# A change to a kernel

A Trainium2 kernel in Tile for eight cores. Each change is traced through the code before it is run; then its result is given, and at the end why.

## The reference

~~~python
import jax, jax.numpy as jnp
from jax import lax
import numpy as np
D_MODEL = 1024
BATCH = 1
SEQ = 512
DEPTH = 2
DEC_BATCH = 1
DEC_SEQ = 1024
PAST_LEN = 128
CONV_WIDTH = D_MODEL // 2
CONV_GROUPS = 8
CONV_K = 31
FOURIER_WIDTH = D_MODEL // 2
FOURIER_GROUPS = 4
FOURIER_GROUP_DIM = FOURIER_WIDTH // FOURIER_GROUPS
SHORT_WIDTH = D_MODEL
SHORT_GROUPS = 16
SHORT_K = 3
EPS = 1e-6
N_EVEN = (DEPTH + 1) // 2
N_ODD = DEPTH // 2
IN_EVEN = 2 * CONV_WIDTH + FOURIER_WIDTH + CONV_WIDTH + FOURIER_WIDTH
IN_ODD = 4 * SHORT_WIDTH
MIX_EVEN = CONV_WIDTH + FOURIER_WIDTH
kernel_name = "hybrid_conformer_fnet_shortconv_encoder"
def rms_norm(x, g):
    xf = x.astype(jnp.float32)
    y = xf * lax.rsqrt(jnp.mean(xf * xf, axis=-1, keepdims=True) + EPS)
    return (y * g.astype(jnp.float32)).astype(x.dtype)
def layer_norm(x, g, b):
    xf = x.astype(jnp.float32)
    mu = jnp.mean(xf, axis=-1, keepdims=True)
    xc = xf - mu
    var = jnp.mean(xc * xc, axis=-1, keepdims=True)
    y = xc * lax.rsqrt(var + EPS) * g.astype(jnp.float32) + b.astype(jnp.float32)
    return y.astype(x.dtype)
def depthwise_conv_centred(x, w, b):
    k, c = w.shape
    pad = (k - 1) // 2
    y = lax.conv_general_dilated(
        x, w[:, None, :].astype(x.dtype),
        window_strides=(1,), padding=[(pad, pad)],
        dimension_numbers=("NWC", "WIO", "NWC"),
        feature_group_count=c)
    return y + b.astype(x.dtype)
def even_layer(x, g_norm, w_in, conv_w, conv_b, ln_g, ln_b, w_four, w_out):
    h = rms_norm(x, g_norm)
    p = h @ w_in
    a_val, a_glu, f_in, a_z, f_z = jnp.split(
        p, [CONV_WIDTH, 2 * CONV_WIDTH, 2 * CONV_WIDTH + FOURIER_WIDTH,
            3 * CONV_WIDTH + FOURIER_WIDTH], axis=-1)
    a = a_val * jax.nn.sigmoid(a_glu)
    a = depthwise_conv_centred(a, conv_w, conv_b)
    a = jax.nn.silu(layer_norm(a, ln_g, ln_b))
    a = a * jax.nn.silu(a_z)
    nb, s, _ = f_in.shape
    fg = f_in.reshape(nb, s, FOURIER_GROUPS, FOURIER_GROUP_DIM)
    fr = jnp.fft.fft2(fg.astype(jnp.float32), axes=(1, 3), norm="ortho").real.astype(x.dtype)
    f = jnp.einsum("bsgc,gcd->bsgd", fr, w_four).reshape(nb, s, FOURIER_WIDTH)
    f = f * jax.nn.silu(f_z)
    y = jnp.concatenate([a, f], axis=-1) @ w_out
    return x + y
def odd_layer(x, g_norm, w_in, conv_w, conv_b, w_out):
    h = rms_norm(x, g_norm)
    p = h @ w_in
    u, bg, cg, z = jnp.split(p, 4, axis=-1)
    v = depthwise_conv_centred(cg * u, conv_w, conv_b)
    y = (bg * v) * jax.nn.silu(z)
    return x + y @ w_out
def trunk(x, ev_norm, ev_w_in, ev_conv_w, ev_conv_b, ev_ln_g, ev_ln_b, ev_w_four, ev_w_out,
          od_norm, od_w_in, od_conv_w, od_conv_b, od_w_out, final_norm):
    for i in range(DEPTH):
        j = i // 2
        if i % 2 == 0:
            x = even_layer(x, ev_norm[j], ev_w_in[j], ev_conv_w[j], ev_conv_b[j],
                           ev_ln_g[j], ev_ln_b[j], ev_w_four[j], ev_w_out[j])
        else:
            x = odd_layer(x, od_norm[j], od_w_in[j], od_conv_w[j], od_conv_b[j], od_w_out[j])
    return rms_norm(x, final_norm)
def setup_float32(seed: int = 0) -> dict:
    key = jax.random.key(0)
    ks = jax.random.split(key, 20)
    f32 = jnp.float32
    nrm = lambda k, shape, scale: jax.random.normal(k, shape, f32) * scale
    return {
        "x_prompt": nrm(ks[0], (BATCH, SEQ, D_MODEL), 1.0),
        "x_sample": nrm(ks[1], (DEC_BATCH, DEC_SEQ, D_MODEL), 1.0),
        "ev_norm": 1.0 + nrm(ks[2], (N_EVEN, D_MODEL), 0.02),
        "ev_w_in": nrm(ks[3], (N_EVEN, D_MODEL, IN_EVEN), D_MODEL ** -0.5),
        "ev_conv_w": nrm(ks[4], (N_EVEN, CONV_K, CONV_WIDTH), CONV_K ** -0.5),
        "ev_conv_b": nrm(ks[5], (N_EVEN, CONV_WIDTH), 0.02),
        "ev_ln_g": 1.0 + nrm(ks[6], (N_EVEN, CONV_WIDTH), 0.02),
        "ev_ln_b": nrm(ks[7], (N_EVEN, CONV_WIDTH), 0.02),
        "ev_w_four": nrm(ks[8], (N_EVEN, FOURIER_GROUPS, FOURIER_GROUP_DIM, FOURIER_GROUP_DIM), FOURIER_GROUP_DIM ** -0.5),
        "ev_w_out": nrm(ks[9], (N_EVEN, MIX_EVEN, D_MODEL), MIX_EVEN ** -0.5),
        "od_norm": 1.0 + nrm(ks[10], (N_ODD, D_MODEL), 0.02),
        "od_w_in": nrm(ks[11], (N_ODD, D_MODEL, IN_ODD), D_MODEL ** -0.5),
        "od_conv_w": nrm(ks[12], (N_ODD, SHORT_K, SHORT_WIDTH), SHORT_K ** -0.5),
        "od_conv_b": nrm(ks[13], (N_ODD, SHORT_WIDTH), 0.02),
        "od_w_out": nrm(ks[14], (N_ODD, SHORT_WIDTH, D_MODEL), SHORT_WIDTH ** -0.5),
        "final_norm": 1.0 + nrm(ks[15], (D_MODEL,), 0.02),
    }
def reference_float32(x_prompt, x_sample, ev_norm, ev_w_in, ev_conv_w, ev_conv_b, ev_ln_g, ev_ln_b,
              ev_w_four, ev_w_out, od_norm, od_w_in, od_conv_w, od_conv_b, od_w_out, final_norm):
    y_prompt = trunk(x_prompt, ev_norm, ev_w_in, ev_conv_w, ev_conv_b, ev_ln_g, ev_ln_b,
                     ev_w_four, ev_w_out, od_norm, od_w_in, od_conv_w, od_conv_b, od_w_out, final_norm)
    y_sample = trunk(x_sample, ev_norm, ev_w_in, ev_conv_w, ev_conv_b, ev_ln_g, ev_ln_b,
                     ev_w_four, ev_w_out, od_norm, od_w_in, od_conv_w, od_conv_b, od_w_out, final_norm)
    return (y_prompt, y_sample)
_drawn_inputs = setup_float32
def setup_float32(seed=0):
    import zlib
    import numpy as np
    out = dict(_drawn_inputs(seed))
    spreads = {}
    factors = {'ev_norm': 3.976,
     'ev_conv_b': 4.745,
     'ev_ln_g': 7.57,
     'ev_ln_b': 8.0,
     'od_norm': 3.038,
     'od_conv_b': 24.499,
     'final_norm': 8.178}
    for name, (base, spread) in spreads.items():
        noise = np.random.default_rng([zlib.crc32(name.encode()), seed]).standard_normal(out[name].shape)
        drawn = base * np.exp(spread * noise) if base else spread * noise
        out[name] = __import__('jax').numpy.asarray(drawn.astype(out[name].dtype))
    for name, factor in factors.items():
        out[name] = (out[name] * factor).astype(out[name].dtype)
    return out
def setup_inputs():
    return {k: jnp.asarray(v).astype(jnp.bfloat16) for k, v in setup_float32(0).items()}
def reference(**inputs):
    out = reference_float32(**{k: v.astype(jnp.float32) for k, v in inputs.items()})
    return jax.tree.map(lambda v: v.astype(jnp.bfloat16), out)
~~~

## The kernel

This version passes the check below.

~~~python
import numpy as np
import ml_dtypes
from concourse import mybir
import concourse.bass as bass
from concourse.libnrt import get_dma_mask_from_physical, PhysicalAddress, logical_to_physical_core_id
BF = mybir.dt.bfloat16
F32 = mybir.dt.float32
ACT = mybir.ActivationFunctionType
ALU = mybir.AluOpType
BFN = ml_dtypes.bfloat16
def input_shard_spec():
    return {}
def _consts():
    ident = np.eye(128)
    stack = np.concatenate([np.eye(64), np.eye(64)], 0)
    c = np.arange(128)
    ang = 2 * np.pi * np.outer(c, c) / 128
    s128 = 1 / np.sqrt(128.0)
    sel = np.zeros((128, 68))
    sel[np.r_[31:97, 127, 0], np.arange(68)] = 1
    small = np.concatenate([ident, stack, np.cos(ang) * s128, np.sin(ang) * s128, sel], 1).astype(BFN)
    i = np.arange(128)
    cs = np.zeros((128, 2, 4, 2, 256))
    cp = np.zeros((128, 4, 2, 128))
    for R in range(4):
        for par in range(2):
            k = 2 * np.arange(256) + par
            th = 2 * np.pi * np.outer(128 * R + i, k) / 1024
            cs[:, 0, R, par] = np.cos(th) / 32
            cs[:, 1, R, par] = -np.sin(th) / 32
            k = 2 * np.arange(128) + par
            th = 2 * np.pi * np.outer(64 * R + i[:64], k) / 512
            cp[:64, R, par] = np.cos(th) / np.sqrt(512.0)
            cp[64:, R, par] = -np.sin(th) / np.sqrt(512.0)
    big = np.concatenate([cs.reshape(128, -1), cp.reshape(128, -1)], 1).astype(BFN)
    sgn = np.where(i % 2 == 0, 1.0, -1.0).astype(np.float32)[:, None]
    mask = np.ones((8, 128, 1), np.float32)
    mask[0, 16:32] = 0
    mask[7, 96:112] = 0
    mask[0, 112:128] = 0
    mask[7, 0:16] = 0
    zero = np.zeros((1, 512), BFN)
    mask2 = mask[:, np.r_[31:97, 127, 0]].reshape(544, 1)
    pair = np.tile(np.eye(32), (4, 4)).astype(np.float32)
    return small, big, sgn, mask.reshape(1024, 1), pair, zero, mask2
def _routes(arm):
    base = arm.logical - arm.logical % 8
    out = []
    for d in range(8):
        ph = logical_to_physical_core_id(base + d)
        pa = PhysicalAddress.from_phys(ph, node_id=arm.pa.node_id)
        mask = get_dma_mask_from_physical(int(arm) % 128, ph)
        out.append((d, pa, [e for e in range(16) if (mask >> e) & 1]))
    return out
def _two_each(arm):
    routes = sorted(_routes(arm), key=lambda r: len(r[2]))
    used, out = set(), []
    for d, pa, eng in routes:
        pick = [e for e in eng if e not in used][:2]
        used |= set(pick)
        out.append((d, pa, sum(1 << e for e in pick)))
    return out
def kernel(tc, ins, outs):
    nc = tc.nc
    small_np, big_np, sgn_np, mask_np, pair_np, zero_np, mask2_np = _consts()
    c_small = nc.inline_tensor(small_np, name="c_small")
    c_big = nc.inline_tensor(big_np, name="c_big")
    c_sgn = nc.inline_tensor(sgn_np, name="c_sgn")
    c_mask = nc.inline_tensor(mask_np, name="c_mask")
    c_zero = nc.inline_tensor(zero_np, name="c_zero")
    c_mask2 = nc.inline_tensor(mask2_np, name="c_mask2")
    c_pair = nc.inline_tensor(pair_np, name="c_pair")
    pid = nc.partition_id()
    prv = (pid + 7) & 7
    nxt = (pid + 1) & 7
    xp, xs = ins["x_prompt"][0], ins["x_sample"][0]
    w_in3 = ins["ev_w_in"][0].rearrange("(k p) c -> p k c", p=128)
    wo3 = ins["ev_w_out"][0].rearrange("(k p) c -> p k c", p=128)
    od3 = ins["od_w_in"][0].rearrange("(k p) c -> p k c", p=128)
    odo3 = ins["od_w_out"][0].rearrange("(k p) c -> p k c", p=128)
    V, S, G, PE = nc.vector, nc.scalar, nc.gpsimd, nc.tensor
    with tc.sbuf_pool(name="sb", bufs=1) as sb, tc.psum_pool(name="psp", bufs=1) as pp:
        def T(shape, dt, name, tag=None, bufs=1):
            if tag is None:
                return sb.tile(shape, dt, name=name)
            return sb.tile(shape, dt, name=name, tag=tag, bufs=bufs)
        def PS(name="ps"):
            return pp.tile([128, 512], F32, name=name, tag="ps", bufs=6)
        def TP(name="tp"):
            return pp.tile([128, 1024], BF, name=name, tag="tp", bufs=2)
        def wload(dst, src, n, step):
            for c in range(0, n, step):
                nc.sync.dma_start(out=dst[:, :, c:c + step], in_=src[:, :, c:c + step])
        nh = T([128, 2], F32, "nh")
        V.memset(nh[:], -0.5)
        warm = T([128, 1], F32, "warm")
        S.activation(warm[:], nh[:, 0:1], ACT.Silu)
        cw = T([16, 8, 2, 64], BF, "cw")
        csm = T([128, 192], BF, "csm")
        csm2 = T([128, 324], BF, "csm2")
        G.dma_start(out=csm[:], in_=c_small[:, 0:192])
        rowa = T([8, 128], BF, "rowa")
        G.dma_start(out=rowa[:], in_=ins["ev_norm"][0].rearrange("(t c) -> t c", c=128))
        cwv = ins["ev_conv_w"][0][0:30].rearrange("(j s) (q c) -> s j q c", s=2, c=64)
        G.dma_start(out=cw[0:15, :, 0], in_=cwv[0])
        G.dma_start(out=cw[0:15, :, 1], in_=cwv[1])
        G.dma_start(out=cw[15:16, :, 0], in_=ins["ev_conv_w"][0][30:31].rearrange("j (q c) -> j q c", c=64))
        G.dma_start(out=cw[15:16, :, 1], in_=c_zero[:, :].rearrange("j (q c) -> j q c", c=64))
        x1 = T([128, 1024], BF, "x1")
        x2 = T([128, 1024], BF, "x2")
        mask = T([128, 1], F32, "mask")
        nc.sync.dma_start(out=x1[:], in_=xs[bass.ds(pid * 128, 128), :])
        S.dma_start(out=x2[32:96], in_=xp[bass.ds(pid * 64, 64), :])
        nc.sync.dma_start(out=x2[0:16], in_=xs[bass.ds(nxt * 128, 16), :])
        S.dma_start(out=x2[16:32], in_=xp[bass.ds(prv * 64 + 48, 16), :])
        nc.sync.dma_start(out=x2[96:112], in_=xp[bass.ds(nxt * 64, 16), :])
        S.dma_start(out=x2[112:128], in_=xs[bass.ds(prv * 128 + 112, 16), :])
        rows = T([52, 128], BF, "rows")
        late = [G.dma_start(out=rows[a:b], in_=v) for a, b, v in (
            (0, 8, ins["od_norm"][0].rearrange("(t c) -> t c", c=128)),
            (8, 12, ins["ev_ln_g"][0].rearrange("(t c) -> t c", c=128)),
            (12, 16, ins["ev_ln_b"][0].rearrange("(t c) -> t c", c=128)),
            (16, 24, ins["od_conv_b"][0].rearrange("(t c) -> t c", c=128)),
            (48, 52, ins["ev_conv_b"][0].rearrange("(t c) -> t c", c=128)),
            (24, 48, ins["od_conv_w"][0].rearrange("k (t c) -> (k t) c", c=128)))]
        nc.sync.dma_start(out=mask[:], in_=c_mask[bass.ds(pid * 128, 128), :])
        ident, stack = csm[:, 0:128], csm[:, 128:192]
        c128 = csm2[:, 0:256]
        sel = csm2[:, 256:324]
        wf = T([128, 4, 128], BF, "wf")
        wi_f = T([128, 8, 512], BF, "wi_f", tag="wi_f")
        nc.sync.dma_start(out=wi_f[:, :, 0:256], in_=w_in3[:, :, 1024:1280])
        S.dma_start(out=csm2[:], in_=c_small[:, 192:516])
        nc.sync.dma_start(out=wf[:], in_=ins["ev_w_four"][0].rearrange("g c d -> c g d"))
        nc.sync.dma_start(out=wi_f[:, :, 256:512], in_=w_in3[:, :, 1280:1536])
        mask2 = T([68, 1], F32, "mask2")
        nc.sync.dma_start(out=mask2[:], in_=c_mask2[bass.ds(pid * 68, 68), :])
        sgn = T([128, 1], F32, "sgn")
        nc.sync.dma_start(out=sgn[:], in_=c_sgn[:, :])
        wi_a = T([128, 8, 1024], BF, "wi_a", tag="wi_a")
        for h in range(2):
            for t in range(2):
                o = 512 * t + 256 * h
                nc.sync.dma_start(out=wi_a[:, :, o:o + 256], in_=w_in3[:, :, o:o + 256])
        cbig = T([128, 4096 + 1024], BF, "cbig", tag="cbig")
        c_s = cbig[:, 0:4096].rearrange("p (t r e m) -> p t r e m", t=2, r=4, e=2)
        c_p = cbig[:, 4096:5120].rearrange("p (r e m) -> p r e m", r=4, e=2)
        wi_z = T([128, 8, 1024], BF, "wi_z", tag="wi_z")
        wo = T([128, 8, 1024], BF, "wo", tag="wo")
        wod = [T([128, 4, 8, 256], BF, f"wod{j}") for j in range(3)]
        gfin = T([128, 1024], BF, "gfin")
        pair = T([128, 128], F32, "pair")
        nc.sync.dma_start(out=gfin[:], in_=ins["final_norm"][:].partition_broadcast(128))
        nc.sync.dma_start(out=pair[:], in_=c_pair[:, :])
        gP2 = T([128, 256], BF, "gfin2")
        for c in range(4):
            nc.sync.dma_start(out=gP2[32 * c:32 * c + 32],
                              in_=ins["final_norm"][256 * c:256 * c + 256].partition_broadcast(32))
        ones = T([128, 128], BF, "ones")
        V.memset(ones[:], 1.0)
        hT = T([128, 8, 256], BF, "hT", tag="hT")
        hT68 = T([128, 8, 68], BF, "hT68")
        y68 = T([128, 8, 68], BF, "y68")
        y128 = T([128, 8, 128], BF, "y128")
        ysend = T([128, 8, 192], BF, "ysend")
        yrecv = T([128, 8, 192], BF, "yrecv")
        fsend = T([128, 514 + 258], BF, "fsend")
        frecv = T([128, 4, 196], BF, "frecv")
        V.memset(fsend[:], 0.0)
        def order(inst, after):
            tc.add_manual_dep(inst.ins, after.ins.name,
                              mybir.DependencyInfo(mybir.DependencyClass.NoSync, mybir.DependencyReason.DATA),
                              reason="order")
        vlast = [None]
        def rstd_of(ss, scale, name, n=1, rows=128, after=None):
            v = T([rows, n], F32, name + "v")
            r = T([rows, n], F32, name + "r")
            i = vlast[0] = V.tensor_scalar(v[:], ss, scale, 1e-6, op0=ALU.mult, op1=ALU.add)
            if after is not None:
                order(i, after)
            G.tensor_tensor(out=r[:], in0=v[:], in1=nh[0:rows, 0:n], op=ALU.pow)
            return r
        def wT_diag(after):
            wT = T([128, 8, 16], BF, "wT")
            wTf = T([128, 8, 16], F32, "wTf")
            tp = TP()
            for q in range(8):
                order(PE.transpose(tp[:, 16 * q:16 * q + 16], cw[:, q].rearrange("p s c -> p (s c)"),
                                   ident[0:16, 0:16]), last_t)
            i = V.tensor_scalar(wT[:].rearrange("p q j -> p (q j)"), tp[:, 0:128], 0.5, None, op0=ALU.mult)
            order(i, after)
            V.tensor_copy(wTf[:, 6:8], wT[:, 6:8])
            diag = T([128, 8, 16, 64], BF, "diag", tag="diag")
            return wT, wTf, diag
        def diag_q(q, after):
            insts = []
            if q >= 6:
                for j in range(16):
                    insts.append(S.activation(diag[:, q, j], stack, ACT.Copy, scale=wTf[:, q, j:j + 1]))
            else:
                eng = G if q in (3, 4, 5) else V
                for j in (0, 8):
                    insts.append(eng.tensor_tensor(
                        out=diag[:, q, j:j + 8], in0=stack.unsqueeze(1).broadcast_to([128, 8, 64]),
                        in1=wT[:, q, j:j + 8].unsqueeze(2).broadcast_to([128, 8, 64]), op=ALU.mult))
            for i in insts:
                order(i, after)
        with tc.collective(replica_groups=[list(range(8))], shared_outs=[yrecv[:], frecv[:]], sems=2) as cc:
            sem1, sem2 = cc.sems
            evg = T([128, 8], F32, "evg")
            psw = PS("psw")
            for i in range(16):
                PE.matmul(psw[:, 0:448], lhsT=ones[:], rhs=fsend[:, 0:448], start=True, stop=True)
            ssh = []
            for nm, xt in (("1", x1), ("2", x2)):
                ss = T([128, 2], F32, "ss" + nm)
                junk = T([128, 1024], BF, "junk" + nm, tag="junk", bufs=2)
                sqa = S.activation(junk[:, 0:512], xt[:, 0:512], ACT.Square, accum_out=ss[:, 0:1])
                sqd = V.scalar_tensor_tensor(junk[:, 512:1024], xt[:, 512:1024], 1.0, xt[:, 512:1024],
                                             op0=ALU.mult, op1=ALU.mult, accum_out=ss[:, 1:2])
                ssh.append((ss, sqa, sqd))
            tp = TP()
            PE.transpose(tp[:, 0:8], rowa[:], ident[0:8, 0:8])
            rr = []
            for nm, (ss, sqa, sqd) in zip("12", ssh):
                va = T([128, 1], F32, "va" + nm)
                vb = T([128, 1], F32, "vb" + nm)
                rt = T([128, 1], F32, "rt" + nm)
                V.tensor_scalar(va[:], ss[:, 1:2], 1.0 / 1024, 1e-6, op0=ALU.mult, op1=ALU.add)
                v2i = V.scalar_tensor_tensor(vb[:], ss[:, 0:1], 1.0 / 1024, va[:], op0=ALU.mult, op1=ALU.add)
                if nm == "1":
                    order(ssh[1][2], v2i)
                pow_inst = G.tensor_tensor(out=rt[:], in0=vb[:], in1=nh[:, 0:1], op=ALU.pow)
                rr.append(rt[:])
            r1, r2 = rr
            order(V.tensor_copy(evg[:], tp[:, 0:8]), v2i)
            for i in late:
                order(i, pow_inst)
            def dscale(r, name, m):
                d = T([128, 128], BF, name)
                if m is None:
                    V.tensor_scalar(d[:], ident, r, None, op0=ALU.mult)
                else:
                    V.tensor_scalar(d[:], ident, r, m[:], op0=ALU.mult, op1=ALU.mult)
                return d
            d1 = dscale(r1, "d1", None)
            d2 = dscale(r2, "d2", mask)
            for xt, d, o, groups in ((x1, d1, 128, ((0, 4, V), (5, 3, S), (4, 1, V))),
                                     (x2, d2, 0, ((0, 4, V), (6, 2, S), (4, 2, V)))):
                for k0, nk, eng in groups:
                    ps = PS()
                    t3 = ps[:, 0:128 * nk].rearrange("p (k c) -> p k c", k=nk)
                    for k in range(nk):
                        last_t = PE.matmul(t3[:, k], lhsT=xt[:, 128 * (k0 + k):128 * (k0 + k) + 128], rhs=d[:],
                                           start=True, stop=True)
                    if eng is V:
                        lastv = V.tensor_tensor(out=hT[:, k0:k0 + nk, o:o + 128], in0=t3,
                                                in1=evg[:, k0:k0 + nk].unsqueeze(2).broadcast_to([128, nk, 128]),
                                                op=ALU.mult)
                    else:
                        for k in range(nk):
                            S.activation(hT[:, k0 + k, o:o + 128], t3[:, k], ACT.Copy,
                                         scale=evg[:, k0 + k:k0 + k + 1])
            fT = T([128, 4, 192], BF, "fT")
            psP = PS()
            f_last = None
            fps = {}
            def fa(g):
                fps[g] = PS()
                for k in range(8):
                    PE.matmul(fps[g][:, 0:128], lhsT=wi_f[:, k, 128 * g:128 * g + 128], rhs=hT[:, k, 128:256],
                              start=(k == 0), stop=(k == 7))
            def fb(g):
                nonlocal f_last
                for k in range(8):
                    f_last = PE.matmul(fps[g][:, 128:192], lhsT=wi_f[:, k, 128 * g:128 * g + 128],
                                       rhs=hT[:, k, 32:96], start=(k == 0), stop=(k == 7))
                S.activation(fT[:, g], fps[g][:, 0:192], ACT.Copy)
            def f_in(g):
                fa(g)
                fb(g)
            def fold(g):
                ps = PS()
                PE.matmul(ps[:, 0:256], lhsT=fT[:, g, 0:128], rhs=CW[:, g].rearrange("p t d -> p (t d)"),
                          start=True, stop=True)
                for t in range(2):
                    PE.matmul(psP[64 * t:64 * t + 64, 128 * g:128 * g + 128], lhsT=fT[:, g, 128:192],
                              rhs=CW[:, g, t], start=True, stop=True, skip_group_check=True)
                src = ps[:, 0:256].rearrange("p (t h d) -> p h t d", t=2, h=2)
                dst = ysend[:, 2 * g:2 * g + 2, 0:128].rearrange("p h (t d) -> p h t d", t=2)
                V.tensor_copy(dst, src)
            fa(0)
            fa(1)
            fb(0)
            CW = T([128, 4, 2, 128], BF, "CW")
            for t in range(2):
                ps = PS()
                order(PE.matmul(ps[:], lhsT=c128[:, 128 * t:128 * t + 128], rhs=wf[:].rearrange("p g d -> p (g d)"),
                                start=True, stop=True), f_last)
                S.activation(CW[:, :, t, :], ps[:].rearrange("p (g d) -> p g d", g=4), ACT.Copy)
            fb(1)
            f_in(2)
            fold(0)
            f_in(3)
            fold(1)
            fold(2)
            fold(3)
            fold_last = V.tensor_copy(ysend[:, :, 128:192], psP[:].rearrange("p (s d) -> p s d", s=8))
            for arm in tc.SwitchCoreId([mybir.EngineType.Pool], n=128):
                me = arm.logical % 8
                cc.remote_dma_fused([
                    bass.RemoteDMATransfer(dma_engine_mask=m, src=ysend[:, d],
                                           dst=bass.Dst(yrecv[:, me], rid=pa.rid, pnc=pa.pnc, write_sem=sem1.sem))
                    for d, pa, m in _two_each(arm)])
            cc.wait_inc(sem1, 16, acquire=[yrecv[:]])
            G.tensor_copy(cbig[0:1, 0:1], ysend[0:1, 7, 188:189])
            nc.sync.dma_start(out=cbig[:], in_=c_big[:, :])
            G.tensor_copy(wi_z[0:1, 0, 0::256], ysend[0:1, 7, 188:192])
            wload(wi_z[:], w_in3[:, :, 1536:2560], 1024, 256)
            wT, wTf, diag = wT_diag(lastv)
            for q in range(2):
                diag_q(q, lastv)
            a2_rest = []
            A2 = T([128, 8, 288], BF, "A2", tag="A2")
            for j in range(4):
                ps = PS()
                for t in range(2):
                    for k in range(8):
                        val_last = PE.matmul(ps[:, 256 * t:256 * t + 256],
                                  lhsT=wi_a[:, k, 512 * t + 128 * j:512 * t + 128 * j + 128],
                                  rhs=hT[:, k, 0:256], start=(k == 0), stop=(k == 7))
                tg = T([128, 256], F32, "tg", tag="tg", bufs=2)
                S.activation(tg[:], ps[:, 256:512], ACT.Tanh, scale=0.5)
                am = T([128, 288], BF, "am", tag="am", bufs=2)
                V.scalar_tensor_tensor(am[:, 15:271], tg[:], 1.0, ps[:, 0:256], op0=ALU.add, op1=ALU.mult)
                V.tensor_copy(am[:, 0:15], am[:, 256:271])
                V.tensor_copy(am[:, 271:288], am[:, 15:32])
                a2_first = V.tensor_copy(A2[0:64, 2 * j, 0:287], am[0:64, 0:287])
                V.tensor_copy(A2[64:128, 2 * j, 0:287], am[0:64, 1:288])
                V.tensor_copy(A2[0:64, 2 * j + 1, 0:287], am[64:128, 0:287])
                a2_op = V.tensor_copy(A2[64:128, 2 * j + 1, 0:287], am[64:128, 1:288])
                if j == 0:
                    a2_mark = a2_op
                else:
                    a2_rest.append(a2_first)
            for d, n, o in ((0, 66, 31), (66, 1, 127), (67, 1, 0)):
                V.tensor_copy(hT68[:, :, d:d + n], hT[:, :, o:o + n])
            z68 = T([128, 8, 68], BF, "z68")
            z128 = T([128, 8, 128], BF, "z128")
            gmarks, gfirst = [], []
            def gate(n, rhs, zt):
                gmarks.clear()
                gfirst.clear()
                for b in range(2):
                    ps = PS()
                    for t in range(4):
                        c = 4 * b + t
                        for k in range(8):
                            mm = PE.matmul(ps[:, n * t:n * t + n], lhsT=wi_z[:, k, 128 * c:128 * c + 128],
                                      rhs=rhs(k), start=(k == 0), stop=(k == 7))
                            if k == 0:
                                gfirst.append(mm)
                        gmarks.append(mm)
                        if t < 3:
                            yield
                    S.activation(zt[:, 4 * b:4 * b + 4], ps[:, 0:4 * n].rearrange("p (t c) -> p t c", t=4), ACT.Silu)
                    yield
            L = T([128, 4, 2, 3, 2, 64], BF, "L", tag="wi_f")
            y4 = yrecv[:].rearrange("p r (b d) -> p r b d", b=3)
            for par, op in ((0, ALU.add), (1, ALU.subtract)):
                order(V.tensor_tensor(out=L[:, :, par, :, 0, :], in0=y4[:, 0:4], in1=y4[:, 4:8], op=op), a2_mark)
            Lv = L[:].rearrange("p r e b u d -> p (r e b) u d")
            l_last = V.tensor_scalar(Lv[:, :, 1, :], Lv[:, :, 0, :], sgn[:], None, op0=ALU.mult)
            for i in a2_rest:
                order(i, l_last)
            psS, psQ = PS(), PS()
            for par in range(2):
                n = 0
                for R in range(4):
                    for t in range(2):
                        PE.matmul(psS[:, 256 * par:256 * par + 256],
                                  lhsT=L[:, R, par, t].rearrange("p u d -> p (u d)"),
                                  rhs=c_s[:, t, R, par], start=(n == 0), stop=(n == 7))
                        n += 1
            for par in range(2):
                for R in range(4):
                    PE.matmul(psQ[:, 128 * par:128 * par + 128],
                              lhsT=L[:, R, par, 2].rearrange("p u d -> p (u d)"),
                              rhs=c_p[:, R, par], start=(R == 0), stop=(R == 3))
            S.activation(fsend[:, 1:513].rearrange("p (m e) -> p e m", e=2),
                         psS[:].rearrange("p (e m) -> p e m", e=2), ACT.Copy)
            V.tensor_copy(fsend[:, 515:771].rearrange("p (m e) -> p e m", e=2),
                          psQ[:, 0:256].rearrange("p (e m) -> p e m", e=2))
            V.tensor_copy(fsend[64:128, 0:1], psS[0:64, 511:512])
            V.tensor_copy(fsend[0:64, 513:514], psS[64:128, 0:1])
            V.tensor_copy(fsend[64:128, 514:515], psQ[0:64, 255:256])
            V.tensor_copy(fsend[0:64, 771:772], psQ[64:128, 0:1])
            for arm in tc.SwitchCoreId([mybir.EngineType.Pool], n=128):
                me = arm.logical % 8
                d0 = 64 * (me % 2)
                trs = []
                for d, pa, m in _two_each(arm):
                    r0 = 64 * (d // 4)
                    o = 128 * (d % 4)
                    op = 514 + 64 * (d % 4)
                    to = lambda ap: bass.Dst(ap, rid=pa.rid, pnc=pa.pnc, write_sem=sem2.sem)
                    trs.append(bass.RemoteDMATransfer(dma_engine_mask=m, pieces=[
                        ([fsend[r0:r0 + 64, op:op + 66]], [to(frecv[d0:d0 + 64, me // 2, 0:66])]),
                        ([fsend[r0:r0 + 64, o:o + 130]], [to(frecv[d0:d0 + 64, me // 2, 66:196])])]))
                cc.remote_dma_fused(trs)
            cc.wait_inc(sem2, 16, acquire=[frecv[:]])
            G.tensor_copy(wo[0:1, 0, 0::256], fsend[0:1, 768:772])
            for w in wod:
                G.tensor_copy(w[0:1, :, 0, 0], fsend[0:1, 768:772])
            wload(wo[:], wo3, 1024, 256)
            for j in range(3):
                for q in range(4):
                    nc.sync.dma_start(out=wod[j][:, q], in_=od3[:, :, 1024 * q + 256 * j:1024 * q + 256 * j + 256])
        for q in range(2, 8):
            diag_q(q, fold_last if q >= 3 else l_last)
        cols = T([128, 52], F32, "cols")
        tp = TP()
        order(PE.transpose(tp[:, 0:52], rows[:], ident[0:52, 0:52]), val_last)
        V.tensor_copy(cols[:], tp[:, 0:52])
        odg, lng, lnb, ocb, ocw = (cols[:, 0:8], cols[:, 8:12], cols[:, 12:16], cols[:, 16:24], cols[:, 24:48])
        cvb = cols[:, 48:52]
        cS = T([128, 4, 128], BF, "cS")
        cP = T([128, 4, 68], BF, "cP")
        def conv(ps, a, j, o, n):
            for t in range(16):
                for h in range(2):
                    mm = PE.matmul(ps[64 * h:64 * h + 64, a:a + n], lhsT=diag[:, 2 * j + h, t],
                                   rhs=A2[:, 2 * j + h, o + 2 * t:o + 2 * t + n], start=(t == 0), stop=(t == 15),
                                   skip_group_check=True)
                    if t == 0 and h == 0:
                        first = mm
            return first, mm
        banks = [PS(), PS()]
        for j in (0, 2, 1, 3):
            ps, u = banks[j // 2], j % 2
            conv(ps, 130 * u, j, 127, 130)
            S.activation(cS[:, j], ps[:, 130 * u + 1:130 * u + 129], ACT.Identity, bias=cvb[:, j:j + 1])
            S.activation(cP[:, j, 66:68], ps[:, 130 * u:130 * u + 130:129], ACT.Identity, bias=cvb[:, j:j + 1])
        def ln_a(src, n, after):
            ps = PS()
            ts = [PE.matmul(ps[0:n, 128 * j:128 * j + 128], lhsT=src[:, j], rhs=ident, start=True, stop=True)
                  for j in range(4)]
            order(ts[0], after)
            st = T([n, 6], F32, f"st{n}")
            mv = T([n, 2], F32, f"mv{n}")
            V.bn_stats(st[:], ps[0:n, :])
            V.bn_aggr(mv[:], st[:])
            r = rstd_of(mv[:, 1:2], 1.0, f"ln{n}", 1, n)
            xn = T([n, 512], BF, f"xn{n}")
            V.tensor_scalar(xn[:], ps[0:n, :], mv[:, 0:1], r[:], op0=ALU.subtract, op1=ALU.mult)
            return xn, ts[-1]
        def ln_b(xn, n, y, after):
            at = PS()
            a3 = at[:, 0:4 * n].rearrange("p (j c) -> p j c", j=4)
            ts = [PE.matmul(a3[:, j], lhsT=xn[:, 128 * j:128 * j + 128], rhs=ident[0:n, 0:n],
                            start=True, stop=True) for j in range(4)]
            order(ts[0], after)
            sa = T([128, 4, n], BF, f"sa{n}")
            for j in range(4):
                S.activation(sa[:, j], a3[:, j], ACT.Silu, scale=lng[:, j:j + 1], bias=lnb[:, j:j + 1])
            return ts[-1], sa
        def finish(n, sa):
            if n == 68:
                V.tensor_tensor(out=y68[:, 0:4], in0=sa[:], in1=z68[:, 0:4], op=ALU.mult)
                for d, nn, z in ((0, 67, 0), (67, 1, 195)):
                    V.tensor_tensor(out=y68[:, 4:8, d:d + nn], in0=frecv[:, :, z:z + nn],
                                    in1=z68[:, 4:8, d:d + nn], op=ALU.mult)
            else:
                V.tensor_tensor(out=y128[:, 0:4], in0=sa[:], in1=z128[:, 0:4], op=ALU.mult)
                V.tensor_tensor(out=y128[:, 4:8], in0=frecv[:, :, 67:195], in1=z128[:, 4:8], op=ALU.mult)
        ps = PS()
        pmarks = []
        for j in range(4):
            pmarks.append(conv(ps, 66 * j, j, 31, 66))
            if j == 2:
                xS = ln_a(cS, 128, pmarks[2][1])
        order(pmarks[3][0], xS[1])
        for j in range(4):
            S.activation(cP[:, j, 0:66], ps[:, 66 * j:66 * j + 66], ACT.Identity, bias=cvb[:, j:j + 1])
        g68 = gate(68, lambda k: hT68[:, k], z68)
        for _ in range(4):
            next(g68)
        f68 = gmarks[-1]
        xP = ln_a(cP, 68, f68)
        for i, _ in enumerate(g68):
            if i == 0:
                order(gfirst[4], xP[1])
        g128 = gate(128, lambda k: hT[:, k, 128:256], z128)
        next(g128)
        bS = ln_b(xS[0], 128, y128, gmarks[0])
        next(g128)
        order(gfirst[1], bS[0])
        next(g128)
        bP = ln_b(xP[0], 68, y68, gmarks[2])
        next(g128)
        order(gfirst[3], bP[0])
        for _ in g128:
            pass
        finish(68, bP[1])
        finish(128, bS[1])
        w = T([128, 4, 8, 256], BF, "wod3", tag="diag")
        for q in range(4):
            wod_last = nc.sync.dma_start(out=w[:, q], in_=od3[:, :, 1024 * q + 768:1024 * q + 1024])
        wod.append(w)
        h2S = T([128, 8, 130], BF, "h2S")
        h2P = T([128, 8, 68], BF, "h2P")
        x2S = T([128, 8, 128], BF, "x2S")
        x2P = T([128, 8, 68], BF, "x2P")
        kord = [4, 5, 6, 7, 0, 1, 2, 3]
        marks = {}
        def mix(n, xt, pick, y, hdst, xdst, m):
            sq = T([128, 8, n], BF, f"sq{n}", tag="h", bufs=2)
            xg = T([128, 8, n], BF, f"xg{n}")
            banks = []
            for b in range(2):
                ps = PS()
                p3 = ps[:, 0:4 * n].rearrange("p (t c) -> p t c", t=4)
                for t in range(4):
                    dt = 4 * b + t
                    PE.matmul(p3[:, t], lhsT=xt[:, 128 * dt:128 * dt + 128], rhs=pick, start=True, stop=False)
                    for i, k in enumerate(kord):
                        lastmm = PE.matmul(p3[:, t], lhsT=wo[:, k, 128 * dt:128 * dt + 128], rhs=y[:, k],
                                  start=False, stop=(i == 7))
                    marks["mix", n, dt] = lastmm
                S.activation(sq[:, 4 * b:4 * b + 4], p3, ACT.Square)
                for t in range(4):
                    dt = 4 * b + t
                    if b == 0:
                        V.tensor_scalar(xg[:, dt], p3[:, t], odg[:, dt:dt + 1], None, op0=ALU.mult)
                    else:
                        S.activation(xg[:, dt], p3[:, t], ACT.Copy, scale=odg[:, dt:dt + 1])
                banks.append(p3)
            pst = pp.tile([128, 512], F32, name="pst", tag="tp", bufs=2)
            for dt in range(8):
                mm = PE.matmul(pst[0:n, 0:1], lhsT=sq[:, dt], rhs=ones[:, 0:1], start=(dt == 0), stop=(dt == 7))
                if dt == 0:
                    marks["stat", n] = mm
            r = rstd_of(pst[0:n, 0:1], 1.0 / 1024, f"m{n}", 1, n)
            dg = T([n, n], BF, f"dg{n}")
            if m is not None:
                V.tensor_scalar(dg[:], ident[0:n, 0:n], r[:], m[:], op0=ALU.mult, op1=ALU.mult)
            else:
                V.tensor_scalar(dg[:], ident[0:n, 0:n], r[:], None, op0=ALU.mult)
            prb = pst[:, 128:256]
            marks["rb", n] = PE.matmul(prb[:, 0:n], lhsT=ones[0:n, :], rhs=dg[:], start=True, stop=True)
            rb = T([128, n], BF, f"rb{n}")
            S.activation(rb[:], prb[:, 0:n], ACT.Copy)
            for b in range(2):
                V.tensor_tensor(out=hdst[:, 4 * b:4 * b + 4], in0=xg[:, 4 * b:4 * b + 4],
                                in1=rb[:].unsqueeze(1).broadcast_to([128, 4, n]), op=ALU.mult)
            for b in range(2):
                S.activation(xdst[:, 4 * b:4 * b + 4], banks[b], ACT.Copy)
        mix(68, x2, sel, y68, h2P[:], x2P, mask2)
        V.tensor_copy(h2S[:, :, 0:1], h2P[:, :, 66:67])
        V.tensor_copy(h2S[:, :, 129:130], h2P[:, :, 67:68])
        mix(128, x1, ident, y128, h2S[:, :, 1:129], x2S, None)
        order(marks["stat", 68], marks["mix", 128, 1])
        order(marks["rb", 68], marks["mix", 128, 4])
        wo2 = T([128, 8, 1024], BF, "wo2", tag="wi_a")
        for c in range(0, 1024, 256):
            order(nc.sync.dma_start(out=wo2[:, :, c:c + 256], in_=odo3[:, :, c:c + 256]), wod_last)
        yS = T([128, 8, 128], BF, "yS", tag="hT")
        yP = T([128, 8, 64], BF, "yP")
        def odd(ct, h, y, n):
            w = wod[ct // 2]
            o = 128 * (ct % 2)
            m = n - 2
            ps = PS()
            p2 = ps if n == 66 else PS()
            f0 = 2 * n if n == 66 else 0
            dst = ((2, ps, 0, n, 0), (0, ps, n, n, 0), (3, p2, f0, m, 1), (1, p2, f0 + m, m, 1))
            for part, p, a, nn, off in dst:
                for k in range(8):
                    mm = PE.matmul(p[:, a:a + nn], lhsT=w[:, part, k, o:o + 128], rhs=h[:, k, off:off + nn],
                              start=(k == 0), stop=(k == 7))
            if n == 66 and ct == 0:
                order(marks["stat", 128], mm)
            if n == 66 and ct == 1:
                order(marks["rb", 128], mm)
            cg = T([128, n], BF, "cg", tag=f"cg{n}", bufs=2)
            sz = T([128, m], BF, "sz", tag=f"sz{n}", bufs=2)
            cu = T([128, n], BF, "cu", tag=f"cu{n}", bufs=2)
            v0 = T([128, m], BF, "v0", tag=f"v0{n}", bufs=2)
            v1 = T([128, m], BF, "v1", tag=f"v1{n}", bufs=2)
            v2 = T([128, m], BF, "v2", tag=f"v2{n}", bufs=2)
            S.activation(cg[:], ps[:, 0:n], ACT.Copy)
            V.tensor_tensor(out=cu[:], in0=cg[:], in1=ps[:, n:2 * n], op=ALU.mult)
            S.activation(v0[:], cu[:, 1:1 + m], ACT.Identity, scale=ocw[:, 8 + ct:9 + ct], bias=ocb[:, ct:ct + 1])
            V.scalar_tensor_tensor(v1[:], cu[:, 0:m], ocw[:, ct:ct + 1], v0[:], op0=ALU.mult, op1=ALU.add)
            V.scalar_tensor_tensor(v2[:], cu[:, 2:2 + m], ocw[:, 16 + ct:17 + ct], v1[:], op0=ALU.mult, op1=ALU.add)
            S.activation(sz[:], p2[:, f0:f0 + m], ACT.Silu)
            V.tensor_tensor(out=sz[:], in0=sz[:], in1=p2[:, f0 + m:f0 + 2 * m], op=ALU.mult)
            V.tensor_tensor(out=y[:, ct], in0=sz[:], in1=v2[:], op=ALU.mult)
        dgc = T([128, 3, 3, 128], BF, "dgc", tag="cbig")
        for ct in (5, 6, 7):
            for tap in range(3):
                G.tensor_scalar(dgc[:, ct - 5, tap], ident, ocw[:, 8 * tap + ct:8 * tap + ct + 1], None, op0=ALU.mult)
        def odd_mm(ct):
            w, o = wod[ct // 2], 128 * (ct % 2)
            ps = PS()
            p2 = ps if ct == 5 else PS()
            f0 = 132 if ct == 5 else 0
            for part, p, a, nn, off in ((2, ps, 0, 66, 0), (0, ps, 66, 66, 0), (3, p2, f0, 64, 1),
                                        (1, p2, f0 + 64, 64, 1)):
                for k in range(8):
                    PE.matmul(p[:, a:a + nn], lhsT=w[:, part, k, o:o + 128], rhs=h2P[:, k, off:off + nn],
                              start=(k == 0), stop=(k == 7))
            cg = T([128, 66], BF, "cg", tag="cg66", bufs=2)
            cu = T([128, 66], BF, "cu", tag="cu66", bufs=2)
            sz = T([128, 64], BF, "sz", tag="sz66", bufs=2)
            S.activation(cg[:], ps[:, 0:66], ACT.Copy)
            V.tensor_tensor(out=cu[:], in0=cg[:], in1=ps[:, 66:132], op=ALU.mult)
            S.activation(sz[:], p2[:, f0:f0 + 64], ACT.Silu)
            V.tensor_tensor(out=sz[:], in0=sz[:], in1=p2[:, f0 + 64:f0 + 128], op=ALU.mult)
            return ps, cu, sz
        def odd_taps(ct, ps, cu, sz):
            for tap in range(3):
                PE.matmul(ps[:, 320:384], lhsT=dgc[:, ct - 5, tap], rhs=cu[:, tap:tap + 64],
                          start=(tap == 0), stop=(tap == 2))
            V.scalar_tensor_tensor(yP[:, ct], ps[:, 320:384], ocb[:, ct:ct + 1], sz[:], op0=ALU.add, op1=ALU.mult)
        gS = T([128, 2, 8, 512], BF, "gS", tag="wi_z")
        gP = [T([128, 8, 256], BF, f"gP{t}", tag=("wo", "A2")[t]) for t in range(2)]
        zero = pid == 0
        with tc.collective(replica_groups=[list(range(8))], shared_outs=[gS[:], gP[0][:], gP[1][:]], sems=4) as cc:
            def gather(dst, o, sem):
                for arm in tc.SwitchCoreId([mybir.EngineType.Pool], n=128):
                    me = arm.logical % 8
                    d, pa, eng = _routes(arm)[0]
                    if me == 0:
                        if sem is cc.sems[0]:
                            cc.wait_entry_barrier(synchronizes=[])
                        cc.wait_inc(sem, 56, acquire=[dst(r) for r in range(1, 8)])
                    else:
                        cc.remote_dma(dst(me), o, remote_sem=sem, pid=pa.pnc, routing_id=pa.rid,
                                      dma_engine_mask=sum(1 << e for e in eng[:8]))
            for ct in range(3):
                odd(ct, h2P, yP, 66)
            for ct in range(8):
                odd(ct, h2S, yS, 130)
            ssh = T([128, 2], F32, "sshF")
            junk = T([128, 1024], BF, "jkF", tag="junk", bufs=2)
            fps = []
            for hh in range(2):
                sl = slice(512 * hh, 512 * hh + 512)
                ps = PS()
                for k in range(8):
                    PE.matmul(ps[:], lhsT=yS[:, k], rhs=wo2[:, k, sl], start=(k == 0), stop=(k == 7),
                              skip_group_check=True)
                    if k == 0:
                        for t in range(4):
                            PE.matmul(ps[:, 128 * t:128 * t + 128], lhsT=x2S[:, 4 * hh + t], rhs=ident,
                                      start=False, stop=False, skip_group_check=True)
                S.activation(junk[:, sl], ps[:], ACT.Square, accum_out=ssh[:, hh:hh + 1])
                fps.append(ps)
            ss = T([128, 1], F32, "ssF")
            V.tensor_tensor(out=ss[:], in0=ssh[:, 0:1], in1=ssh[:, 1:2], op=ALU.add)
            r = rstd_of(ss[:], 1.0 / 1024, "fS")
            oS = T([128, 2, 512], BF, "oS", tag="h", bufs=2)
            oview = outs[1][0].rearrange("(r p) f -> p r f", r=8)
            for hh in range(2):
                sl = slice(512 * hh, 512 * hh + 512)
                i = V.scalar_tensor_tensor(oS[:, hh], fps[hh][:], r[:], gfin[:, sl], op0=ALU.mult, op1=ALU.mult)
                if hh == 1:
                    stt1 = i
                gather(lambda q: gS[:, hh, q], oS[:, hh], cc.sems[hh])
            for hh in range(2):
                nc.sync.dma_start(out=oview[:, 0, 512 * hh:512 * hh + 512], in_=oS[:, hh], cond=zero)
                nc.sync.dma_start(out=oview[:, 1:8, 512 * hh:512 * hh + 512], in_=gS[:, hh, 1:8], cond=zero)
            for ct in range(3, 5):
                odd(ct, h2P, yP, 66)
            t5 = odd_mm(5)
            t6 = odd_mm(6)
            odd_taps(5, *t5)
            t7 = odd_mm(7)
            odd_taps(6, *t6)
            accs = [pp.tile([128, 512], F32, name="acc", tag="tp", bufs=2) for _ in range(2)]
            for k in range(8):
                if k == 3:
                    odd_taps(7, *t7)
                for t in range(2):
                    for c in range(4):
                        PE.matmul(accs[t][32 * c:32 * c + 32, 0:256], lhsT=yP[:, k, 32 * t:32 * t + 32],
                                  rhs=wo2[:, k, 256 * c:256 * c + 256],
                                  start=(k == 0), stop=(k == 7), skip_group_check=True)
                    if k == 0:
                        for u in range(2):
                            for c in range(4):
                                PE.matmul(accs[t][32 * c:32 * c + 32, 128 * u:128 * u + 128],
                                          lhsT=x2P[:, 2 * c + u, 1 + 32 * t:33 + 32 * t], rhs=ident,
                                          start=False, stop=False, skip_group_check=True)
            pview = outs[0][0].rearrange("(r t p) f -> t p r f", r=8, t=2)
            rP = []
            for t in range(2):
                ps = accs[t]
                junk = T([128, 256], BF, "jkP", tag="junk", bufs=2)
                ssP = T([128, 1], F32, f"ssP{t}")
                S.activation(junk[:], ps[:, 0:256], ACT.Square, accum_out=ssP[:])
                ps1 = PS()
                PE.matmul(ps1[:, 0:1], lhsT=pair[:], rhs=ssP[:], start=True, stop=True)
                rP.append(rstd_of(ps1[:, 0:1], 1.0 / 1024, f"fP{t}"))
            v_last = vlast[0]
            for t in range(2):
                i = V.scalar_tensor_tensor(gP[t][:, 0], accs[t][:, 0:256], rP[t][:], gP2[:], op0=ALU.mult,
                                           op1=ALU.mult)
                order(i, v_last)
                gather(lambda q: gP[t][:, q], gP[t][:, 0], cc.sems[2 + t])
            for t in range(2):
                for c in range(4):
                    q = (nc.sync, S)[c % 2]
                    q.dma_start(out=pview[t, :, :, 256 * c:256 * c + 256], in_=gP[t][32 * c:32 * c + 32], cond=zero)
~~~

## The check

Each version is built for the chip and then run in the instruction-level simulator with its race detector on. The run must end, and the outputs must be finite and agree with the reference within bounds. A version can fail by a data race, a semaphore race, a deadlock, NaN or inf, wrong values, a read of memory that it has not written, or a refusal by the build. The simulator fills memory that was never written with NaN and refuses most reads of bytes that still belong to an earlier tile. Tile gives a tile its slot at its first write; tiles of one tag take their slots in the order in which the code first writes them, while other ready work may be reordered; a deadlock over slots is found when the kernel is built. The race detector takes semaphore waits and drains, with what follows from them, as order. Queue order serves between TensorE's matmuls and transposes, except in the row-tile case below; on another engine it does not order a compute instruction's write after an earlier compute instruction's read, whatever the distance. It also counts as data races, when nothing orders them, two engines on one PSUM bank and 32-partition quadrant, reads included; two matmuls from different row tiles of one tiling mode into one bank and quadrant; and two Pool instructions in which different Q7 cores both read or both write the same 16 partitions, the cores being counted from each operand's start partition. A wait on an engine's compute instruction covers its earlier compute instructions. Most reads of SBUF or PSUM bytes last written under another tensor's name are refused, padding included.

## Change 1, to the kernel above

~~~diff
--- before.py
+++ after.py
@@ -582,9 +582,9 @@
                 order(marks["stat", 128], mm)
             if n == 66 and ct == 1:
                 order(marks["rb", 128], mm)
-            cg = T([128, n], BF, "cg", tag=f"cg{n}", bufs=2)
-            sz = T([128, m], BF, "sz", tag=f"sz{n}", bufs=2)
-            cu = T([128, n], BF, "cu", tag=f"cu{n}", bufs=2)
+            cg = T([128, n], BF, "cg", tag=f"cg{n}", bufs=3 if n == 66 else 2)
+            sz = T([128, m], BF, "sz", tag=f"sz{n}", bufs=3 if n == 66 else 2)
+            cu = T([128, n], BF, "cu", tag=f"cu{n}", bufs=3 if n == 66 else 2)
             v0 = T([128, m], BF, "v0", tag=f"v0{n}", bufs=2)
             v1 = T([128, m], BF, "v1", tag=f"v1{n}", bufs=2)
             v2 = T([128, m], BF, "v2", tag=f"v2{n}", bufs=2)
@@ -596,23 +596,23 @@
             S.activation(sz[:], p2[:, f0:f0 + m], ACT.Silu)
             V.tensor_tensor(out=sz[:], in0=sz[:], in1=p2[:, f0 + m:f0 + 2 * m], op=ALU.mult)
             V.tensor_tensor(out=y[:, ct], in0=sz[:], in1=v2[:], op=ALU.mult)
-        dgc = T([128, 3, 3, 128], BF, "dgc", tag="cbig")
-        for ct in (5, 6, 7):
+        dgc = T([128, 5, 3, 128], BF, "dgc", tag="cbig")
+        for ct in range(3, 8):
             for tap in range(3):
-                G.tensor_scalar(dgc[:, ct - 5, tap], ident, ocw[:, 8 * tap + ct:8 * tap + ct + 1], None, op0=ALU.mult)
+                G.tensor_scalar(dgc[:, ct - 3, tap], ident, ocw[:, 8 * tap + ct:8 * tap + ct + 1], None, op0=ALU.mult)
         def odd_mm(ct):
             w, o = wod[ct // 2], 128 * (ct % 2)
             ps = PS()
-            p2 = ps if ct == 5 else PS()
-            f0 = 132 if ct == 5 else 0
+            p2 = ps if ct < 7 else PS()
+            f0 = 132 if ct < 7 else 0
             for part, p, a, nn, off in ((2, ps, 0, 66, 0), (0, ps, 66, 66, 0), (3, p2, f0, 64, 1),
                                         (1, p2, f0 + 64, 64, 1)):
                 for k in range(8):
                     PE.matmul(p[:, a:a + nn], lhsT=w[:, part, k, o:o + 128], rhs=h2P[:, k, off:off + nn],
                               start=(k == 0), stop=(k == 7))
-            cg = T([128, 66], BF, "cg", tag="cg66", bufs=2)
-            cu = T([128, 66], BF, "cu", tag="cu66", bufs=2)
-            sz = T([128, 64], BF, "sz", tag="sz66", bufs=2)
+            cg = T([128, 66], BF, "cg", tag="cg66", bufs=3)
+            cu = T([128, 66], BF, "cu", tag="cu66", bufs=3)
+            sz = T([128, 64], BF, "sz", tag="sz66", bufs=3)
             S.activation(cg[:], ps[:, 0:66], ACT.Copy)
             V.tensor_tensor(out=cu[:], in0=cg[:], in1=ps[:, 66:132], op=ALU.mult)
             S.activation(sz[:], p2[:, f0:f0 + 64], ACT.Silu)
@@ -620,7 +620,7 @@
             return ps, cu, sz
         def odd_taps(ct, ps, cu, sz):
             for tap in range(3):
-                PE.matmul(ps[:, 320:384], lhsT=dgc[:, ct - 5, tap], rhs=cu[:, tap:tap + 64],
+                PE.matmul(ps[:, 320:384], lhsT=dgc[:, ct - 3, tap], rhs=cu[:, tap:tap + 64],
                           start=(tap == 0), stop=(tap == 2))
             V.scalar_tensor_tensor(yP[:, ct], ps[:, 320:384], ocb[:, ct:ct + 1], sz[:], op0=ALU.add, op1=ALU.mult)
         gS = T([128, 2, 8, 512], BF, "gS", tag="wi_z")
@@ -671,28 +671,26 @@
             for hh in range(2):
                 nc.sync.dma_start(out=oview[:, 0, 512 * hh:512 * hh + 512], in_=oS[:, hh], cond=zero)
                 nc.sync.dma_start(out=oview[:, 1:8, 512 * hh:512 * hh + 512], in_=gS[:, hh, 1:8], cond=zero)
-            for ct in range(3, 5):
-                odd(ct, h2P, yP, 66)
-            t5 = odd_mm(5)
-            t6 = odd_mm(6)
-            odd_taps(5, *t5)
-            t7 = odd_mm(7)
-            odd_taps(6, *t6)
+            tl = {ct: odd_mm(ct) for ct in range(3, 7)}
+            odd_taps(3, *tl[3])
+            tl[7] = odd_mm(7)
+            odd_taps(4, *tl[4])
             accs = [pp.tile([128, 512], F32, name="acc", tag="tp", bufs=2) for _ in range(2)]
+            for t in range(2):
+                for u in range(2):
+                    for c in range(4):
+                        PE.matmul(accs[t][32 * c:32 * c + 32, 128 * u:128 * u + 128],
+                                  lhsT=x2P[:, 2 * c + u, 1 + 32 * t:33 + 32 * t], rhs=ident,
+                                  start=True, stop=False, skip_group_check=True)
+            taps = {0: 5, 3: 6, 5: 7}
             for k in range(8):
-                if k == 3:
-                    odd_taps(7, *t7)
+                if k in taps:
+                    odd_taps(taps[k], *tl[taps[k]])
                 for t in range(2):
                     for c in range(4):
                         PE.matmul(accs[t][32 * c:32 * c + 32, 0:256], lhsT=yP[:, k, 32 * t:32 * t + 32],
                                   rhs=wo2[:, k, 256 * c:256 * c + 256],
-                                  start=(k == 0), stop=(k == 7), skip_group_check=True)
-                    if k == 0:
-                        for u in range(2):
-                            for c in range(4):
-                                PE.matmul(accs[t][32 * c:32 * c + 32, 128 * u:128 * u + 128],
-                                          lhsT=x2P[:, 2 * c + u, 1 + 32 * t:33 + 32 * t], rhs=ident,
-                                          start=False, stop=False, skip_group_check=True)
+                                  start=False, stop=(k == 7), skip_group_check=True)
             pview = outs[0][0].rearrange("(r t p) f -> t p r f", r=8, t=2)
             rP = []
             for t in range(2):
~~~

### Trace

1. The hunks in order.
   - (a) `odd`: tags `cg66`, `sz66`, `cu66` go from 2 to 3 buffers when n is 66; the 130 tags stay at 2.
   - (b) `dgc` becomes [128, 5, 3, 128] in tag `cbig`; Pool fills it for ct 3 to 7 at index ct-3.
   - (c) `odd_mm`: `p2 = ps` for ct below 7 (was only ct 5), and the three tags get 3 buffers.
   - (d) `odd_taps`: the `dgc` index becomes ct-3.
   - (e) The `odd` calls for ct 3, 4 become `odd_mm`; four `odd_mm` (3 to 6) are issued before `odd_taps(3)`, then `odd_mm(7)` and `odd_taps(4)`.
   - (f) The residual matmuls from `x2P` into `accs[t]` move ahead of the k loop with `start=True`; the `yP` matmuls all have `start=False`. Taps for 5, 6, 7 run at k = 0, 3, 5.

2. Hunk (b), size. `dgc` takes 5*3*128*2 = 3840 bytes per partition; `cbig` holds 5120*2 = 10240 in the same slot, and a slot is as large as its largest tile. No growth. The last readers of `cbig` are the `psS` and `psQ` matmuls, long before, and Tile makes the first write of `dgc` depend on the release. Each [128,128] block read as `lhsT` is one that `G.tensor_scalar` wrote under the name `dgc`. Its operands `ident` and `ocw` are SBUF tiles starting at partition 0, which Pool may read. Consecutive Pool writes all start at partition 0, so each core stays on its own 16 partitions. Closed.

3. Hunk (d), indices. ct = 3 gives 0, ct = 5 gives 2, ct = 7 gives 4, within 5. `ocw` column 8*tap+ct: for ct 3, columns 3, 11, 19; for ct 7, 7, 15, 23, within 24. In `odd` the coefficients are `ct`, `8+ct`, `16+ct` for shifts 0, 1, 2; the taps match those.

4. Hunk (c), columns. For ct 3 to 6 one bank holds 0:66, 66:132, 132:196, 196:260, and the taps at 320:384, all inside 512. Does a later group's `start=True` harm an earlier one in the bank? It clears bits, not data, and each group of eight ends before the next starts, so no later add targets the earlier columns. The tap group clears bits again after all four are complete. Could taps on TensorE meet a ScalarE or VectorE read of the same bank? Those readers act on the same tile `ps`, and Tile serializes two engines on one bank within a tensor. Closed.

5. Hunk (e), PSUM slots. Tag `ps` has 6 banks. The two `fps` banks are held until the two `oS` writes. `odd_mm(3)` to `odd_mm(6)` take four more: 6 in use. `odd_mm(7)` needs two banks, `ps` and `p2`. These come from the `fps` banks, whose last reader is `V.scalar_tensor_tensor(oS[:, hh], ...)`, or from bank 3 after `odd_taps(3)`. Neither depends on `odd_mm(7)`. Later `ps1` needs a bank each for two t; banks 3 and 4 are free by then. No cycle.

6. Hunk (e), SBUF slots. Is there a cycle over three `sz66` slots with four `odd_mm` ahead of the first taps? `sz` for ct 3, 4, 5 occupy all three. `sz` for ct 6 needs ct 3's slot, released by the stt in `odd_taps(3)`. In code order that stt stands after ct 6's `sz` multiply on VectorE. Strict code order would lock, but the first write of ct 6's `sz` is merely not ready without a slot; the stt for ct 3 needs only `dgc`, `cu` of ct 3, its `sz` and its bank, none of which waits on ct 6. Ready work may be taken first, so it runs and frees the slot. `cu` of ct 6 needs ct 3's taps on TensorE only. ct 7's `cu` and `sz` take the slots of ct 4, freed by `odd_taps(4)`, which likewise depends on nothing of ct 7. No `order` edge joins these. The dependency graph has no cycle; a little doubt remains about how the scheduler picks.

7. Coverage of `yP`. Columns 0 to 2 come from `odd`, 3 and 4 from taps before the loop, 5 at k = 0, 6 at k = 3, 7 at k = 5; each before the matmul with that k. Closed.

8. Hunk (f), operands. `x2P` [128, 8, 68] is fully written by `mix(68, ...)`, and its slice 1+32t to 33+32t ends at 65. `ident` is [128,128]. Output partitions 32c:32c+32 are one quadrant each, and every matmul uses all 128 rows, so there is one row tile: no row-tile conflict in a bank. The `tp` tag's two slots were held last by the `pst` tiles, whose readers finish in `mix`. Legal.

9. Hunk (f), written bits. By hand for t = 0, quadrant c = 0. The loop order is t, then u, then c.
   - u = 0, c = 0: `start=True` on columns 0:128 with `x2P[:, 0]`. Bits of the bank in partitions 0-31 are cleared, columns 0:128 are overwritten and their bits set.
   - u = 0, c = 1, 2, 3: other quadrants, which have their own bits.
   - u = 1, c = 0: `start=True` on columns 128:256 with `x2P[:, 1]`. What does this clear? The Trainium skill's PSUM page says that a matmul with `first_mm` clears the bits of the whole 2 KiB bank over the quadrants written, whichever bytes it writes. So the bits of columns 0:128 in partitions 0-31 become clear; their data stays. Columns 128:256 get their bits.
   - k = 0, c = 0: `PE.matmul(accs[0][0:32, 0:256], ..., start=False, ...)`. Columns 128:256 have their bits set and are added to; columns 0:128 have theirs clear, so the product overwrites the residual.
   - k = 1 to 7: all bits set, all columns accumulate.

10. Does anything restore the bits or the residual between u = 1 and k = 0? Only `odd_taps(5)` lies there, and it writes another bank. TensorE writes land in program order. Could a reordering by Tile change it? Both u = 0 and u = 1 write the same tile `accs[t]`, in disjoint columns; even if they swapped, the other half would lose its residual, since whichever `start=True` is last in the quadrant clears the bits of the first. In the earlier version only the k = 0 matmul over 0:256 had `start=True`, with the residuals `start=False` after it, so nothing was cleared in between. `skip_group_check=True` turns off the group check on these matmuls, and the PSUM page says that the hardware raises no error for such a clear.

11. Effect. Same for c = 1, 2, 3 and t = 1: in each 256-column chunk of the prompt output, columns 0:128 hold `yP @ wo2` without x. That is 512 of 1024 features on every row of `y_prompt`. x is a residual stream of order one or more, and `gP2` multiplies the result by a gain of about 8. The sum of squares behind `rP` also changes, so the other half is scaled wrongly. All values stay finite: the overwritten words are written before they are read.

12. Remaining: the `acc` readers `S.activation` and the stt are unchanged. The growth of the three tags is a few hundred bytes.

13. Ranking. The cleared residual in step 9 is certain on every schedule; the slot question of step 6 is only a residual doubt about the build. The forecast is that the version builds, runs to its end without a race, and returns a finite but wrong `y_prompt`.

Verdict before the run: it gives wrong values (chance of passing: 3 in 100).

### Result

The version gave wrong values.

~~~text
AssertionError: relative error 1.513635e-01 > 2e-2
assert 0.15136353326744745 < 0.02
~~~

## Trying a fix

Step 9 found this fault: `start=True` at u = 1 clears the bits of columns 0:128, so the k = 0 product overwrites that residual. The wrong prompt values fit the message's relative error 1.513635e-01 against 2e-2. The repair starts each bank and quadrant only once, at u = 0.

~~~diff
--- before.py
+++ after.py
@@ -682,5 +682,5 @@
                         PE.matmul(accs[t][32 * c:32 * c + 32, 128 * u:128 * u + 128],
                                   lhsT=x2P[:, 2 * c + u, 1 + 32 * t:33 + 32 * t], rhs=ident,
-                                  start=True, stop=False, skip_group_check=True)
+                                  start=(u == 0), stop=False, skip_group_check=True)
             taps = {0: 5, 3: 6, 5: 7}
             for k in range(8):
~~~

At u = 0 each quadrant's bits are cleared and columns 0:128 are set; u = 1 finds 128:256 clear and overwrites them, so k = 0 adds to both halves. The new condition is that u = 1 must follow u = 0 in each bank and quadrant, which is the order in which the code writes them. No slot, space or matmul count changes. The failing version already built and ran to its end, so a second hidden value fault is the main doubt. Chance of passing: 93 in 100.

The patched version passed the check.

The run passed, which bears out the cause, and the patch cures the fault: each `accs[t]` quadrant is started once, and both halves keep the residual. It gives up no part of the change and adds no order. It rests on TensorE issuing `u = 0` before `u = 1`, the order in which the code writes them into one bank of the same tile `accs[t]`. The single hunks were not tested alone, and the patched version was not run on a chip.

## Why change 1 failed

The Trainium skill's PSUM page gives the deciding rule: a `first_mm` matmul clears the written bits of the whole 2 KiB bank over the quadrants it writes, and leaves the data. Before the change one start covered 0:256 at k = 0, and both residual halves were added after it with `start=False`, when their bits were set. A chip would be harmed too: the page measured this on trn2, with no error raised. This kernel was not run on a chip.

The trace in hindsight. The forecast was right. Step 9 decided it, by following the bits of one quadrant through `u = 0`, `u = 1` and k = 0; step 11's count of 512 features recounts correctly (four chunks of 128).

Step 10 is false in "Only `odd_taps(5)` lies there". Between the last `u = 1` matmul of `accs[0]` and its k = 0 product also stand the eight residual matmuls of `accs[1]`; they write another bank, so the conclusion holds.

Step 6 left a doubt about the three `sz66` slots. The failing version reached a value comparison, so it built, and the patched version keeps the same four `odd_mm` calls ahead of `odd_taps(3)`; the doubt is settled. Step 5's finding of no cycle over the banks is likewise borne out.

To carry over. When several `start=True` matmuls write different columns of one PSUM bank and quadrant and a later `start=False` matmul is meant to add to all of them, trace the written bits: each start clears the whole bank in that quadrant, so only the last one's columns will accumulate.
